# A change to a kernel

A Trainium2 kernel in Tile. Each change is traced through the code before it is run; then its result is given, and at the end why.

## The inputs

From the reference program:

~~~python
D_MODEL = 1024
BATCH = 1
SEQ = 256
DEPTH = 2
DEC_BATCH = 8
DEC_SEQ = 16
PAST_LEN = 512
CHUNK = 64
N_A_LAYERS = DEPTH // 2
N_B_LAYERS = DEPTH - N_A_LAYERS
SSM_EXPAND = 2
SSM_INNER = SSM_EXPAND * D_MODEL
SSM_HEAD_DIM = 64
SSM_HEADS = SSM_INNER // SSM_HEAD_DIM
SSM_STATE = 128
SSM_GROUPS = 8
SSM_HEADS_PER_GROUP = SSM_HEADS // SSM_GROUPS
CONV_WIDTH = 4
CONV_DIM = SSM_INNER + 2 * SSM_GROUPS * SSM_STATE
SSM_IN_DIM = SSM_INNER + CONV_DIM + SSM_HEADS
WINDOW = 128
WIN_CHUNKS = WINDOW // CHUNK
ATTN_HEADS = 16
KV_HEADS = 4
ATTN_HEAD_DIM = 64
Q_PER_KV = ATTN_HEADS // KV_HEADS
KV_DIM = KV_HEADS * ATTN_HEAD_DIM
PEER_HEADS = 8
PEER_NKEYS = 128
PEER_EXPERTS = PEER_NKEYS * PEER_NKEYS
PEER_QDIM = 256
PEER_HALF = PEER_QDIM // 2
PEER_TOPK = 16
PEER_TOKEN_BLOCK = 128
EPS = 1e-6
kernel_name = 'yoco_ssd_swa_sink_peer_stream_step'
~~~

The reference program's inputs, by name, type and shape:

~~~text
x_prompt: float32 [1, 256, 1024]
x_sample: float32 [8, 16, 1024]
state_ssm: float32 [1, 8, 32, 64, 128]
state_conv: float32 [1, 8, 3, 4096]
cache_k_win: float32 [8, 128, 4, 64]
cache_v_win: float32 [8, 128, 4, 64]
norm_mix: float32 [2, 1024]
norm_ffn: float32 [2, 1024]
norm_kv: float32 [1024]
norm_final: float32 [1024]
m_w_in: float32 [1, 1024, 6176]
m_conv_w: float32 [1, 4, 4096]
m_conv_b: float32 [1, 4096]
m_dt_bias: float32 [1, 32]
m_a_log: float32 [1, 32]
m_d_skip: float32 [1, 32]
m_norm: float32 [1, 2048]
m_w_out: float32 [1, 2048, 1024]
a_w_kv: float32 [1024, 512]
a_b_kv: float32 [512]
a_w_q: float32 [1, 1024, 1024]
a_b_q: float32 [1, 1024]
a_sinks: float32 [1, 16]
a_w_o: float32 [1, 1024, 1024]
a_b_o: float32 [1, 1024]
p_w_q: float32 [2, 1024, 2048]
p_sub_k1: float32 [2, 128, 128]
p_sub_k2: float32 [2, 128, 128]
p_u: float32 [2, 16384, 1024]
p_v: float32 [2, 16384, 1024]
~~~

## The kernel

This version passes the check below. Parts that the changes do not touch are left out, as marked.

~~~python
from contextlib import ExitStack, contextmanager
from itertools import chain
import concourse.bass as bass
import concourse.tile as tile
from concourse import mybir
from concourse.masks import make_identity
from concourse._compat import with_exitstack
F32 = mybir.dt.float32
F32R = mybir.dt.float32r
I32 = mybir.dt.int32
U32 = mybir.dt.uint32
BF16 = mybir.dt.bfloat16
F16 = mybir.dt.float16
AF = mybir.ActivationFunctionType
OP = mybir.AluOpType
AX = mybir.AxisListType
P = 128
D = 1024
KD = D // P
NB = 3
NP = 256
NT = NB * P
NSEQ = 8
HELD = (mybir.EngineType.PE, mybir.EngineType.DVE, mybir.EngineType.Activation)
TS = 16
# ... lines 26 to 29 left out
PH = 8
TOPK = 16
NKEY = 128
NEG = -1.0e30
# ... lines 34 to 58 left out
V_DUE = [82, 85, 90, 96, 103, 148, 156, 162, 167, 173, 178, 183, 188, 193, 199, 211,
# ... lines 60 to 62 left out
def encoder_step(ctx: ExitStack, tc: tile.TileContext, t_in, t_out):
# ... lines 64 to 66 left out
    def T(pl, shape, dt=F32, tag=None, bufs=None):
        n_names[0] += 1
        return pl.tile(shape, dt, tag=tag, name=f"{tag}_{n_names[0]}", **({} if bufs is None else {"bufs": bufs}))
    const = ctx.enter_context(tc.tile_pool(name="const", bufs=1))
# ... lines 71 to 74 left out
    pin = tc.keep_in_program_order
    @contextmanager
    def in_order(engines=HELD):
        traced = nc.cur_bb.bb.instructions
        n, last = len(traced), {}
        for i in traced:
            last[i.engine] = i
        kind = mybir.DependencyInfo(mybir.DependencyClass.NoSync, mybir.DependencyReason.DATA)
        yield
        for i in traced[n:]:
            if i.engine in engines:
                if i.engine in last:
                    tc.add_manual_dep(i, last[i.engine].name, kind, reason="in order")
                last[i.engine] = i
    def bank(shape):
        return T(psum, shape, F32, tag="bank", bufs=8)
# ... lines 91 to 94 left out
    ident = T(const, [P, P], F32, tag="ident")
    make_identity(nc, ident)
    ioh = T(const, [P, P], F16, tag="ioh")
    with tc.tile_pool(name="iota", bufs=1, side="right") as iota:
# ... lines 99 to 103 left out
    gcol = T(const, [P, 5, KD], F32, tag="gcol")
    sync.dma_start(gcol, t_in["g_cols"])
    same_q = T(const, [P, GR], F32, tag="same_q")
    T(const, [P, 24], F32, tag="fill")
    dve.tensor_reduce(same_q, ident.rearrange("p (q i) -> p q i", i=TG), axis=AX.X, op=OP.add)
    last_lo = [None]
    def split(hi, lo, raw, scale=None):
        hi32 = hi.bitcast(F32)
        if scale is None:
            act.copy(hi, raw)
            dve.tensor_tensor(lo, raw, hi32, op=OP.subtract)
        else:
            act.activation(hi, raw, AF.Copy, scale=scale)
            last_lo[0] = dve.scalar_tensor_tensor(lo, raw, scale, hi32, op0=OP.mult, op1=OP.subtract)
        return hi, lo
    more, turn_of = {}, {}
    def ring(n, dt, tag, bufs):
        if n == D and tag in more:
            pl, extra = more[tag]
            turn_of[tag] = (turn_of.get(tag, -1) + 1) % (bufs + extra)
            if turn_of[tag] >= bufs:
                return T(pl, [P, n], dt, tag=tag + "x", bufs=extra)
        return T(stream, [P, n], dt, tag=tag, bufs=bufs)
    def load_raw(src, n=D):
        raw = ring(n, F32, "raw", 4)
        sync.dma_start(raw, src)
        return raw
    def load_split(src, n=D):
        return split_raw(load_raw(src, n), n)
    def split_raw(raw, n=D):
        hi = ring(n, F32R, "hi", 2)
        lo = ring(n, F32R, "lo", 2)
        return split(hi, lo, raw)
    def gemm_cols(ps, wt, xhi, xlo, c0, c1):
        whi, wlo = wt
        for k in range(KD):
            s = slice(k * P, (k + 1) * P)
            pe.matmul(ps, whi[:, s], xhi[:, k, c0:c1], start=(k == 0), stop=False)
            pe.matmul(ps, whi[:, s], xlo[:, k, c0:c1], start=False, stop=False)
            pe.matmul(ps, wlo[:, s], xhi[:, k, c0:c1], start=False, stop=(k == KD - 1))
    def gemm_rows(accs, terms, first, last):
        for b, halves in enumerate(accs):
            n = halves[0].shape[-1]
            m = len(halves)
            for part in ([[hf] for hf in range(m)] if last else [range(m)]):
                for i, ((whi, wlo), xhi, xlo) in enumerate(terms):
                    st, sp = first and i == 0, last and i == len(terms) - 1
                    for x, w, s_, e_ in ((xhi(b), whi, st, False), (xhi(b), wlo, False, False), (xlo(b), whi, False, sp)):
                        for hf in part:
                            mm = pe.matmul(halves[hf], x, w[:, hf * n:(hf + 1) * n], start=s_, stop=e_)
                            if len(terms) > 1:
                                pin(mm)
    def gemm_row_loop(accs, terms):
        held, n = [], 0
        for term, more in terms:
# ... lines 159 to 162 left out
    class Norm:
# ... lines 164 to 168 left out
        def square(self, b, hf, out=None):
            act.activation(bank([P, 512]) if out is None else out, self.h[:, b, hf * 512:hf * 512 + 512], AF.Square,
                           scale=1.0 / 32, accum_out=self.s2[:, b, hf:hf + 1])
# ... lines 172 to 175 left out
        def scale(self, b, out, parts=1):
# ... lines 177 to 181 left out
        T(pl, [P, 56], F32, tag="fill")
    def open_h():
        hold["pool"] = tc.tile_pool(name="resid", bufs=1, side="right")
# ... lines 185 to 190 left out
    def mamba(h_src):
        with ExitStack() as c:
# ... lines 193 to 207 left out
            with tc.tile_pool(name="mxn", bufs=1) as xn_pool:
                xn = T(xn_pool, [P, NB, D], F32, tag="xn")
                nrm = Norm(h)
# ... lines 211 to 227 left out
            two = c.enter_context(tc.tile_pool(name="m2", bufs=2))
# ... lines 229 to 261 left out
            if True:
                def steps():
# ... lines 264 to 319 left out
                    pt = bank([P, P])
# ... lines 321 to 334 left out
                class Conv:
# ... lines 336 to 341 left out
                    def evict(self, ps):
# ... lines 343 to 348 left out
                        act.activation(self.cv[:, :CVW], xp[:, 0:CVW], AF.Identity, scale=convw[:, ci, 0:1],
                                       bias=convb[:, ci:ci + 1])
# ... lines 351 to 368 left out
                class Group:
# ... lines 370 to 485 left out
                    def fade_outer(self):
                        self.yo = T(two, [P, 2, 256], F32, tag="yo", bufs=1)
# ... lines 488 to 490 left out
                    def outputs(self, last=False):
                        if last:
# ... lines 493 to 500 left out
                    def add_outer(self):
                        for j in range(2):
                            for b in (1, 2):
                                pe.matmul(self.pY[j][:, b * P:(b + 1) * P], self.yo[:, b - 1, j * P:(j + 1) * P], ident,
                                          start=False, stop=(b == 2))
                    def gated(self, j):
                        if j == 0:
                            self.y = T(two, [P, 2, NT], F32, tag="y", bufs=1)
# ... lines 509 to 523 left out
                    def turn(self):
                        for j in range(2):
                            ct = 2 * self.g + j
                            split(yhi[:, ct], ylo[:, ct], self.y[:, j], scale=ng[:, ct:ct + 1])
# ... lines 528 to 532 left out
                    def s0_products(self, qs):
                        self.pss = {q: bank([P, 2, 256]) for q in qs}
                        for w in range(2):
                            for q in qs:
                                rows = slice(32 * q, 32 * q + 32)
                                pin(pe.matmul(self.pss[q][:, w], self.Bt[rows, 2 + w], self.xde[rows, 2],
                                              start=True, stop=True, tile_position=(32 * q, 0)))
                    def s0_sum(self):
                        for q, ps in self.pss.items():
# ... lines 542 to 556 left out
                next(st_)
# ... lines 558 to 560 left out
                next(st_, None)
# ... lines 562 to 583 left out
                for nm in ("k", "v"):
                    pin(pool.dma_start(t_out["sm_" + nm][:, 0:P - TS, :], t_in["cache_" + nm][:, TS:P, :]))
                raws = [load_raw(source(*tiles[i])) for i in range(2)]
                gs[2].fetch_ab()
                wt = split_raw(raws.pop(0))
                pend = None
                with in_order(HELD + (mybir.EngineType.Pool,)):
                    for i, (g, k) in enumerate(tiles):
                        c, p, nx = gs[g], gs[g - 1], gs[g + 1] if g + 1 < GROUPS else None
                        ps = bank([P, NT])
                        whi, wlo = wt
                        for kk in range(KD):
                            w = whi[:, kk * P:(kk + 1) * P]
                            pe.matmul(ps, w, xhi[:, kk], start=(kk == 0), stop=False)
                            pe.matmul(ps, w, xlo[:, kk], start=False, stop=False)
                        raws.append(load_raw(source(*tiles[i + 2]) if i + 2 < len(tiles)
# ... lines 600 to 602 left out
                        elif k == "x1" and nx:
                            nx.fetch_ab()
                        nhi, nlo = ring(D, F32R, "hi", 2), ring(D, F32R, "lo", 2)
                        raw = raws.pop(0)
                        act.copy(nhi, raw)
                        if pend and pend[0]:
                            pend[0].evict(pend[2])
                        elif pend:
# ... lines 611 to 616 left out
                        for kk in range(KD):
                            pe.matmul(ps, wlo[:, kk * P:(kk + 1) * P], xhi[:, kk], start=False, stop=(kk == KD - 1))
# ... lines 619 to 621 left out
                        dve.tensor_tensor(nlo, raw, nhi.bitcast(F32), op=OP.subtract)
# ... lines 623 to 627 left out
                        elif k == "c":
                            p.s0_fade()
                        elif k == "x0":
                            for j in range(2):
                                p.gated(j)
                        elif k == "x1":
# ... lines 634 to 636 left out
                        elif k == "z0":
                            p.s0_sum()
                        elif k == "z1":
# ... lines 640 to 647 left out
                        elif k == "x0":
                            c.spread()
                        elif k == "z1":
                            c.b_keep()
                        if k == "b":
                            c.BT = out = T(two, [P, NT], F32, tag="BT")
                        elif k == "c":
                            c.CT = out = T(two, [P, NT], F32, tag="CT")
                        elif k == "x0":
                            c.xs = T(two, [P, 2, NT], F32, tag="xs", bufs=1)
                        elif k == "z0":
                            c.zs = T(two, [P, 2, NT], F32, tag="zs", bufs=1)
                        if k[0] == "x":
                            out = c.xs[:, int(k[1])]
                        elif k[0] == "z":
# ... lines 663 to 669 left out
                        elif k == "c":
                            p.add_outer()
                        elif k == "x1":
                            p.s0_products(range(4))
                        elif k == "z0":
                            c.pairs()
                            c.b_turn()
                        else:
                            for b in range(NB):
                                c.x_turn(b)
                    act.activation(pend[1], pend[2], AF.Silu)
                    for b in range(NB):
                        gs[-1].x_scale(b)
                ready = [wt, split_raw(raws.pop(0))]
                last = gs[-1]
                accs = [[bank([P, 512]) for _ in range(2)] for _ in range(NB)]
                psq = []
                def out_terms():
                    for ct in range(16):
                        if ct == 2:
                            last.states()
                            last.outputs(True)
                        elif ct == 4:
                            last.finish()
                        elif ct == 5:
                            last.turn()
                        elif ct == 7:
                            last.carry(2)
                        elif ct == 9:
                            psq.append(bank([P, NB]))
                            for b in range(NB):
                                pe.matmul(psq[0][:, b:b + 1], ssq[:, b * P:(b + 1) * P], ones1[:, 0:1], start=True, stop=True)
                            last.store()
                            sync.dma_start(t_out["convs"], cst)
                        yield (ready[ct] if ct < 2 else load_split(t_in["w_out"][ct * P:(ct + 1) * P, :]),
                               lambda b, ct=ct: yhi[:, ct, b * P:(b + 1) * P],
                               lambda b, ct=ct: ylo[:, ct, b * P:(b + 1) * P]), 15 - ct
                gemm_row_loop(accs, out_terms())
                ry = T(small, [P, NB], F32, tag="ry")
                dve.tensor_scalar(ry, psq[0], 1.0 / INNER, EPS, op0=OP.mult, op1=OP.add)
                rs = T(small, [P, NB], F32, tag="rs")
                pool.tensor_tensor(rs, ry, mhalf, op=OP.pow)
                def add(b, hf):
                    hh = h[:, b, hf * 512:(hf + 1) * 512]
                    dve.scalar_tensor_tensor(hh, accs[b][hf], rs[:, b:b + 1], hh, op0=OP.mult, op1=OP.add)
                hold["add"] = add
    def attention():
        with ExitStack() as c:
            one = c.enter_context(tc.tile_pool(name="a1", bufs=1))
            two = c.enter_context(tc.tile_pool(name="a2", bufs=2))
            T(two, [P, 32], F32, tag="fill", bufs=1)
            h = hold["h"]
            bq = T(one, [P, 8], F32, tag="bq")
            bkv = T(one, [P, 512], F32, tag="bkv")
            snk = T(one, [P, 16], F32, tag="snk")
            nsnk = T(one, [P, 16], F32, tag="nsnk")
            snks = T(one, [P, 2], F32, tag="snks")
            nsnks = T(one, [P, 2], F32, tag="nsnks")
            T(one, [P, 8], F32, tag="fill")
            ck = T(one, [64, NSEQ, 4, P], F32, tag="ck")
            cv = T(one, [P, NSEQ, 256], F32, tag="cv")
            bo = T(one, [P, D], F32, tag="bo")
            def constants():
                def row(t, src):
                    pin(pool.dma_start(t, bass.AP(tensor=src.tensor, offset=src.offset, ap=[[0, P], [1, t.shape[-1]]])))
                pin(pool.dma_start(bq, t_in["b_q"]))
                row(bkv, t_in["b_kv"])
                row(snk, t_in["sinks"])
                pin(pool.dma_start(snks, t_in["sinks_s"]))
                pin(pool.dma_start(ck, t_in["ckT"]))
# ... lines 740 to 754 stand in the diff
                    pool.memset(maskS[:, s, P + s * TS:P + (s + 1) * TS], 0.0)
            oT = T(c.enter_context(tc.tile_pool(name="ao", bufs=1)), [P, 8, NT], F32, tag="oT")
            one = c.enter_context(tc.tile_pool(name="a4", bufs=1))
            qT = T(one, [P, 8, NT], F32, tag="qT")
            kv = T(one, [P, NB, 512], F32, tag="kv")
            qs = T(one, [64, NSEQ, 4, 4, TS], F32, tag="qs")
            kT = T(one, [P, 4, NT], F32, tag="kT")
            xpool = c.enter_context(tc.tile_pool(name="ax", bufs=1))
            kctx = tc.tile_pool(name="akx", bufs=1)
            kpool = kctx.__enter__()
            xn = oT.rearrange("p c t -> p (c t)").rearrange("p (b d) -> p b d", d=D)
            ends, nrm = hold.pop("end")
# ... lines 767 to 772 stand in the diff
                    if k not in turned:
                        turned[k] = bank([P, NT])
                    for b in bs:
                        pe.transpose(turned[k][:, b * P:(b + 1) * P], xn[:, b, k * P:(k + 1) * P], ident)
            with in_order():
# ... lines 778 to 901 stand in the diff
                        dve.tensor_copy(pT, pt)
                    else:
                        act.copy(pT, pt)
                    PT[u].append(pT)
            def values(u):
                kind, i, n = u
                pT = PT.pop(u)
                if kind == "p":
                    po = bank([P, 2, P])
                    nkb = (1, 2)[i]
# ... lines 912 to 919 stand in the diff
                    for s in range(2):
                        for h2 in range(2):
                            vs = slice((2 * n + h2) * 64, (2 * n + h2) * 64 + 64)
                            for kb in range(2):
                                v = cv[:, 2 * i + s, vs] if kb == 0 else kv[:, 2, 256 + vs.start:256 + vs.stop]
# ... lines 925 to 932 stand in the diff
            todo = []
            for n in range(4):
# ... lines 935 to 979 stand in the diff
            hold["add"] = add
    def peer(l):
        with ExitStack() as c:
            one = c.enter_context(tc.tile_pool(name="p1", bufs=1))
            eidU = T(one, [P, GR, TG], I32, tag="eidU")
            gU = T(one, [P, TG], F32, tag="gU")
            cU = T(one, [P, TG], F32, tag="cU")
            e1T = T(one, [P, NP, 2], F16, tag="e1T")
            e2T = T(one, [P, NP, 2], F16, tag="e2T")
            g2 = T(one, [P, NP, 2, 2], F16, tag="g2")
            gT = T(one, [P, P], F32, tag="gT")
            eidT = T(one, [P, P], I32, tag="eidT")
            HE = NKEY // 2
            gpools = [c.enter_context(tc.tile_pool(name="pg0", bufs=1))]
            G = [T(gpools[0], [P, HE, NP], F32, tag="G0"), None]
            qp0 = tc.tile_pool(name="pq0", bufs=1)
            qpool0 = qp0.__enter__()
            qp = tc.tile_pool(name="pq", bufs=1)
            qpool = qp.__enter__()
            gap = lambda n, i: T(qpool, [P, n // 4], F32, tag=f"gap{i}")
            sk = T(qpool0, [P, 2, P], F32, tag="sk")
            sync.dma_start(sk, t_in["sub_k"][l])
            qTp = T(qpool0, [P, 2 * PH, NP], F32, tag="qTp")
            gap(192, 0)
            qhi = T(qpool, [P, KD, NT], F32R, tag="qhi")
            qlo = T(qpool, [P, KD, NT], F32R, tag="qlo")
            gap(64, 1)
            grow = G[0][:, HE - 4:].rearrange("p e t -> p (e t)")
            src = t_in["ffn_rows"][l]
            sync.dma_start(grow, bass.AP(tensor=src.tensor, offset=src.offset, ap=[[0, P], [1, D]]))
            h = hold["h"]
            add = hold.pop("add")
            xn = [qTp[:, 4 * b:4 * b + 4].rearrange("p c t -> p (c t)") for b in range(NB)]
            lent = tc.tile_pool(name="pe0", bufs=1)
            lpool = lent.__enter__()
            more.update(hi=(lpool, 1), lo=(lpool, 1))
            turn_of.update(hi=1, lo=1)
            raws = [load_raw(t_in["p_w_q"][l, ct]) for ct in range(2)]
            nrm = Norm(h)
            def sums(b, hf):
                add(b, hf)
                nrm.square(b, hf, xn[b][:, hf * 512:hf * 512 + 512])
            turned = {}
            def turn(ks, bs):
                for k in ks:
                    if k not in turned:
                        turned[k] = bank([P, NT])
                    for b in bs:
                        pe.transpose(turned[k][:, b * P:(b + 1) * P], xn[b][:, k * P:(k + 1) * P], ident)
            spill = T(dram, [P, NB, D], F32, tag=f"hd{l}")
            with in_order():
                wq = [split_raw(raws[0])]
                sums(0, 0)
                sums(0, 1)
                sums(1, 0)
                nrm.rstd(0)
                nrm.scale(0, xn[0])
                sums(1, 1)
                sums(2, 0)
                nrm.rstd(1)
                sums(2, 1)
                nrm.scale(1, xn[1])
                nrm.rstd(2)
                nrm.scale(2, xn[2], 2)
                for b in range(2):
                    turn(range(6), [b])
# ... lines 1046 to 1048 left out
            xfctx = tc.tile_pool(name="pxf", bufs=1, side="right")
            xfpool = xfctx.__enter__()
            xf = T(xfpool, [P, KD, NP], F32, tag="xf")
            fill(xfpool)
            def exact(k):
                act.activation(xf[:, k], turned[k][:, :NP], AF.Copy, scale=gcol[:, 2 + l, k:k + 1])
            def ready(k):
                return split(qhi[:, k], qlo[:, k], turned[k], scale=gcol[:, 2 + l, k:k + 1])
            with in_order():
                turn(range(6), [2])
                ahead = [bank([P, NT]) for _ in range(2)]
                hi1 = ring(D, F32R, "hi", 2)
                lo1 = ring(D, F32R, "lo", 2)
                act.copy(hi1, raws[1])
                for k in range(KD):
# ... lines 1064 to 1067 left out
                    pe.matmul(ahead[0], wq[0][0][:, ks], qhi[:, k], start=(k == 0), stop=False)
                    pe.matmul(ahead[1], hi1[:, ks], qhi[:, k], start=(k == 0), stop=False)
                    pe.matmul(ahead[0], wq[0][0][:, ks], qlo[:, k], start=False, stop=False)
                    pe.matmul(ahead[1], hi1[:, ks], qlo[:, k], start=False, stop=False)
                    pe.matmul(ahead[0], wq[0][1][:, ks], qhi[:, k], start=False, stop=(k == KD - 1))
                    if k in (1, 2):
                        turn([k + 5], range(NB))
                for k in range(2, KD):
                    exact(k)
                dve.tensor_tensor(lo1, raws[1], hi1.bitcast(F32), op=OP.subtract)
                for k in range(KD):
                    pe.matmul(ahead[1], lo1[:, k * P:(k + 1) * P], qhi[:, k], start=False, stop=(k == KD - 1))
                wq.append(load_split(t_in["p_w_q"][l, 2]))
# ... lines 1081 to 1094 left out
            VS, CI, IX, ES = {}, {}, {}, {}
# ... lines 1096 to 1099 left out
            def top16(vals, idx, src):
                tmp = T(qpool, list(src.shape), F32, tag=f"tk{src.shape[-1]}", bufs=2)
# ... lines 1102 to 1106 left out
            def route(b, hd, q1, q2):
# ... lines 1108 to 1116 left out
                for i in range(2):
                    top16(v[:, i], IX[b][:, i, hd], ps[:, i])
                    yield
                cand = T(qpool, [P, NCAND], F32, tag="cand", bufs=2)
                for c0, i0, i1, n in ((0, 0, 2, 16), (32, 2, 8, 8), (80, 8, 16, 1)):
                    m = i1 - i0
                    dve.tensor_tensor(cand[:, c0:c0 + m * n].rearrange("p (a b) -> p a b", b=n),
# ... lines 1124 to 1126 left out
                yield
            def decode(b, hs):
# ... lines 1129 to 1144 left out
                dve.tensor_tensor(ij[:, 1], p, m, op=OP.subtract)
                yield
# ... lines 1147 to 1153 left out
                yield
# ... lines 1155 to 1157 left out
                yield
# ... lines 1159 to 1163 left out
                yield
            def group(tok, g):
                return tok.rearrange("p (c g r) -> p g c r", c=4, g=GR)[:, g]
            def route_end(b):
                vs = VS[b]
                g = T(qpool, [P, PH, TOPK], F32, tag="gate", bufs=1)
                dve.tensor_tensor(g, vs, vs[:, :, 0:1].to_broadcast([P, PH, TOPK]), op=OP.subtract)
                act.activation(g, g, AF.Exp)
                den = T(qpool, [P, PH], F32, tag="gden", bufs=1)
                dve.tensor_reduce(den, g, axis=AX.X, op=OP.add)
                dve.reciprocal(den, den)
                dve.tensor_tensor(g, g, den.unsqueeze(2).to_broadcast([P, PH, TOPK]), op=OP.mult)
                es = [ES[b][:, 0], ES[b][:, 1]]
                if b == 2:
                    dve.tensor_scalar(es[0], es[0], float(NKEY), float(l * NKEY * NKEY), op0=OP.mult, op1=OP.add)
                    dve.tensor_tensor(es[0], es[0], es[1], op=OP.add)
                for _ in range(DELAY[b == 2]):
                    yield
                rest = gT if b == 2 else T(qpool, [P, P], F32, tag="gcols")
                srcs = [(g, rest)]
                srcs += ([(es[0], eidT)] if b == 2 else
                         [(es[0], e1T[:, b * P:(b + 1) * P]), (es[1], e2T[:, b * P:(b + 1) * P])])
                ps = bank([P, 3, P])
                for i, (s_, d_) in enumerate(srcs):
                    pin(pe.transpose(ps[:, i], s_.rearrange("p h k -> p (h k)"), ident))
                for i, (s_, d_) in enumerate(srcs):
                    twice = len(d_.shape) == 3
                    dve.tensor_copy(d_, ps[:, i].unsqueeze(2).to_broadcast([P, P, 2]) if twice else ps[:, i])
                if b == 2:
# ... lines 1193 to 1197 left out
                    for _ in range(DELAY[1]):
                        yield
                    pu = bank([P, GR + 1, TG])
                    for g_ in range(GR + 1):
                        for q in range(GR):
                            pin(pe.matmul(pu[:, g_], lay[:, g_], ident[:, q * TG:(q + 1) * TG],
# ... lines 1204 to 1206 left out
                yield
                if b < 2:
                    bs = slice(b * P, (b + 1) * P)
                    dve.tensor_scalar(g2[:, bs, 0], rest.unsqueeze(2).to_broadcast([P, P, 2]), GSCALE, None, op0=OP.mult)
                    dve.scalar_tensor_tensor(rest, rest, GSCALE, g2[:, bs, 0, 0], op0=OP.mult, op1=OP.subtract)
                    dve.tensor_copy(g2[:, bs, 1], rest.unsqueeze(2).to_broadcast([P, P, 2]))
            def routing(b, query):
                for hd in range(PH):
                    while query(hd) is None:
                        yield
                    yield from route(b, hd, *query(hd))
                    if hd % 4 == 3:
                        yield from decode(b, slice(hd - 3, hd + 1))
                yield from route_end(b)
            def pull(gen, n):
                for _ in range(n):
                    if next(gen, gen) is gen:
                        return False
                return True
            qs = []
            sample = routing(2, lambda hd: qs[2 * hd:2 * hd + 2] if len(qs) > 2 * hd + 1 else None)
            def prompt_query(b):
                return lambda hd: ([qTp[:, 2 * hd + i, b * P:(b + 1) * P] for i in range(2)]
                                   if len(qs) > 2 * hd + 1 else None)
            prompt = chain(routing(0, prompt_query(0)), routing(1, prompt_query(1)))
            for ct in range(2 * PH):
                if ct < 2:
                    ps = ahead[ct]
                else:
                    ps = bank([P, NT])
                    gemm_cols(ps, wq[1] if ct == 2 else load_split(t_in["p_w_q"][l, ct]), qhi, qlo, 0, NT)
                qs.append(T(qpool, [P, P], F32, tag="qs", bufs=4))
                act.copy(qs[ct], ps[:, NP:])
                act.copy(qTp[:, ct], ps[:, :NP])
                pull(sample, 2)
                if ct >= EARLY[0]:
# ... lines 1243 to 1245 left out
            def gather(tile_, tab, idx):
                pool.indirect_dma_start(out=tile_, out_offset=None, in_=tab,
                                        in_offset=bass.IndirectOffsetOnAxis(ap=idx, axis=0))
                return tile_
            def fetch_u(k):
                if k < P:
                    g, j = divmod(k, TG)
                    extra = k % 4 == 3 and k >= more.get("u", P)
                    tile_ = T(lpool, [P, D], F32, tag="gathx", bufs=1) if extra else T(one, [P, D], F32, tag="gath", bufs=3)
                    urows[k] = gather(tile_, t_in["p_u"], eidU[:, g, j:j + 1])
            def fetch_v(n, s):
                half, e = slot = tuple(v_slot(n, s))
                taken[slot] = 2 * NKEY + HE
                room[0] -= 1
                tile_ = G[half][:, e:e + 4].rearrange("p e t -> p (e t)")
# ... lines 1261 to 1278 left out
            def u_item(k):
# ... lines 1280 to 1284 left out
                tile_ = urows.pop(k)
# ... lines 1286 to 1400 left out
            accs, tail = [], []
# ... lines 1402 to 1456 left out
            def quads(s):
# ... lines 1458 to 1460 left out
                first = 4 * sum(d < 2 * HE for d in V_DUE)
# ... lines 1462 to 1500 left out
            gpools.append(c.enter_context(tc.tile_pool(name="pg1", bufs=1)))
# ... lines 1502 to 1513 left out
            for e2 in range(HE):
                if mult:
                    w_mult(*mult.pop())
                nxt = u_weights(HE + e2 + 1) if e2 < HE - 1 else v_weights(0)
# ... lines 1518 to 1535 left out
            lpool = (lent := tc.tile_pool(name="pe1", bufs=1, side="right")).__enter__()
# ... lines 1537 to 1542 left out
            for e2 in range(2 * HE):
# ... lines 1544 to 1564 left out
                if e2 == AHEAD - 1:
# ... lines 1566 to 1568 left out
                    nrm = Norm(h)
# ... lines 1570 to 1577 left out
    def final():
        with tc.tile_pool(name="f0", bufs=1) as low, tc.tile_pool(name="f1", bufs=1) as one:
# ... lines 1580 to 1582 left out
            ends, nrm = hold.pop("end")
# ... lines 1584 to 1679 left out
    t_in = {k: nc.dram_tensor(f"in_{k}", v.shape, _mybir.dt.from_np(v.dtype), kind="ExternalInput").ap()
            for k, v in arrays.items()}
# ... lines 1682 to 1686 left out
~~~

## The check

Each version is built for the chip and then run in the instruction-level simulator with its race detector on. The run must end, and the outputs must be finite and agree with the reference within bounds. A version can fail by a data race, a semaphore race, a deadlock, NaN or inf, wrong values, a read of memory that it has not written, or a refusal by the build. The simulator fills memory that was never written with NaN and refuses most reads of bytes that still belong to an earlier tile. Tile gives a tile its slot at its first write; tiles of one tag take their slots in the order in which the code first writes them, while other ready work may be reordered; a deadlock over slots is found when the kernel is built.

## Change 1, to the kernel above

~~~diff
--- before.py
+++ after.py
@@ -740,15 +740,8 @@
                 pin(pool.dma_start(cv, t_in["cache_v"].rearrange("s k d -> k s d")))
                 row(bo, t_in["b_o"])
             idb = T(one, [P, P], BF16, tag="idb")
-            mask0 = T(one, [P, 2, P], BF16, tag="mask0")
-            mask1 = T(one, [P, 2, NP], BF16, tag="mask1")
             maskS = T(one, [P, NSEQ, NP], BF16, tag="maskS")
             def masked():
-                pool.memset(mask0, 0.0)
-                pool.memset(mask0[0:64, :, 64:128], NEG)
-                pool.memset(mask1, 0.0)
-                pool.memset(mask1[0:64, :, 192:256], NEG)
-                pool.memset(mask1[64:128, :, 0:64], NEG)
                 pool.memset(maskS[:, :, 0:P], 0.0)
                 pool.memset(maskS[:, :, P:], NEG)
                 for s in range(NSEQ):
@@ -767,6 +760,17 @@
             khi, klo = [T(kpool, [P, KD, NT], F32R, tag="xhi0"), T(kpool, [P, KD, NT], F32R, tag="xlo0")]
             qhi, qlo = [T(xpool, [P, KD, NT], F32R, tag="xhi1"), T(xpool, [P, KD, NT], F32R, tag="xlo1")]
             kw = {0: load_raw(t_in["w_kv"][0:P, :], 512)}
+            stream_of = [t_in["w_q"][ct] for ct in range(8)] + [t_in["w_o"][ct * P:(ct + 1) * P, :]
+                                                               for ct in (0, 1, 2, 3, 0, 1, 2, 3, 4, 5, 6, 7)]
+            ahead_, wts = [], []
+            def load_ahead(n):
+                while stream_of and len(ahead_) < n:
+                    ahead_.append(load_raw(stream_of.pop(0)))
+            def step_weights():
+                load_ahead(2)
+                if ahead_:
+                    wts.append(split_raw(ahead_.pop(0)))
+                    load_ahead(2)
             turned = {}
             def turn(ks, bs):
                 for k in ks:
@@ -778,124 +782,159 @@
                 nrm.scale(2, xn[:, 2])
                 nrm.rstd(0)
                 ends(1, 0)
-                hi0 = ring(512, F32R, "hi", 2)
-                lo0 = ring(512, F32R, "lo", 2)
-                act.copy(hi0, kw[0])
                 ends(1, 1)
                 nrm.scale(0, xn[:, 0])
                 nrm.rstd(1)
-                dve.tensor_tensor(lo0, kw[0], hi0.bitcast(F32), op=OP.subtract)
                 nrm.scale(1, xn[:, 1], 2)
+                hi0 = ring(512, F32R, "hi", 2)
+                lo0 = ring(512, F32R, "lo", 2)
+                split(hi0, lo0, kw[0])
                 for b, n in ((2, 3), (0, 2), (1, 1)):
                     for _ in range(n):
                         turn(range(5), [b])
                 wt = hi0, lo0
                 accs = [[bank([P, 512])] for _ in range(NB)]
+                def kv_part(k):
+                    return split(khi[:, k], klo[:, k], turned[k], scale=gcol[:, 4, k:k + 1])
+                def q_part(k):
+                    return split(qhi[:, k], qlo[:, k], turned[k], scale=gcol[:, 1, k:k + 1])
+                kv_part(0)
                 for k in range(KD):
-                    split(khi[:, k], klo[:, k], turned[k], scale=gcol[:, 4, k:k + 1])
-                    nxt = load_split(t_in["w_kv"][(k + 1) * P:(k + 2) * P, :], 512) if k < KD - 1 else None
                     if k:
-                        split(qhi[:, k - 1], qlo[:, k - 1], turned[k - 1], scale=gcol[:, 1, k - 1:k])
+                        q_part(k - 1)
+                    if k < KD - 1:
+                        nxt = load_split(t_in["w_kv"][(k + 1) * P:(k + 2) * P, :], 512)
+                        kv_part(k + 1)
+                    else:
+                        q_part(k)
+                        step_weights()
                     gemm_rows(accs, [(wt, lambda b: khi[:, k, b * P:(b + 1) * P], lambda b: klo[:, k, b * P:(b + 1) * P])],
                               k == 0, k == KD - 1)
                     wt = nxt
                     if 1 <= k < 4:
                         turn([k + 4], DONE)
-                split(qhi[:, KD - 1], qlo[:, KD - 1], turned[KD - 1], scale=gcol[:, 1, KD - 1:KD])
+                def q_tile(ct):
+                    whi, wlo = wts.pop(0)
+                    ps = bank([P, NT])
+                    for k in range(KD):
+                        w = whi[:, k * P:(k + 1) * P]
+                        pe.matmul(ps, w, qhi[:, k], start=(k == 0), stop=False)
+                        pe.matmul(ps, w, qlo[:, k], start=False, stop=False)
+                    yield
+                    for k in range(KD):
+                        pe.matmul(ps, wlo[:, k * P:(k + 1) * P], qhi[:, k], start=False, stop=(k == KD - 1))
+                    q_out.append((ct, ps))
+                    yield
+                def q_evict():
+                    while q_out:
+                        ct, ps = q_out.pop(0)
+                        act.activation(qT[:, ct], ps, AF.Identity, bias=bq[:, ct:ct + 1])
+                        n, g2 = divmod(ct, 2)
+                        for half in range(2):
+                            dve.tensor_copy(qs[:, :, n, 2 * g2 + half],
+                                            qT[64 * half:64 * half + 64, ct, NP:].rearrange("p (s t) -> p s t", t=TS))
+                def k_turn(n):
+                    ps = bank([P, NT])
+                    for r2 in range(2):
+                        for b in range(NB):
+                            pe.matmul(ps[64 * r2:64 * r2 + 64, b * P:(b + 1) * P], kv[:, b, n * 64:(n + 1) * 64], ident,
+                                      start=True, stop=True)
+                    return ps
+                q_out = []
+                for _ in q_tile(0):
+                    pass
+                for b in range(NB):
+                    dve.tensor_tensor(kv[:, b], accs[b][0], bkv, op=OP.add)
+                step_weights()
                 dve.tensor_copy(idb, ident)
+                dve.tensor_scalar(nsnk, snk, -1.0, None, op0=OP.mult)
+                dve.tensor_scalar(nsnks, snks, -1.0, None, op0=OP.mult)
+                q_evict()
+                pk = k_turn(0)
+                act.copy(kT[:, 0], pk)
+                for _ in q_tile(1):
+                    pass
+                step_weights()
+                q_evict()
+                for n in range(1, 4):
+                    pk = k_turn(n)
+                    act.copy(kT[:, n], pk)
             with tc.issue_after(nrm.last.ins):
                 masked()
                 constants()
             kctx.__exit__(None, None, None)
-            def q_tile(ct):
-                ps = bank([P, NT])
-                gemm_cols(ps, load_split(t_in["w_q"][ct]), qhi, qlo, 0, NT)
-                act.activation(qT[:, ct], ps, AF.Identity, bias=bq[:, ct:ct + 1])
-                n, g2 = divmod(ct, 2)
-                for half in range(2):
-                    dve.tensor_copy(qs[:, :, n, 2 * g2 + half],
-                                    qT[64 * half:64 * half + 64, ct, NP:].rearrange("p (s t) -> p s t", t=TS))
-            q_tile(0)
-            q_tile(1)
-            for b in range(NB):
-                dve.tensor_tensor(kv[:, b], accs[b][0], bkv, op=OP.add)
-            dve.tensor_scalar(nsnk, snk, -1.0, None, op0=OP.mult)
-            dve.tensor_scalar(nsnks, snks, -1.0, None, op0=OP.mult)
-            for n in range(4):
-                ps = bank([P, NT])
-                for r2 in range(2):
-                    for b in range(NB):
-                        pe.matmul(ps[64 * r2:64 * r2 + 64, b * P:(b + 1) * P], kv[:, b, n * 64:(n + 1) * 64], ident,
-                                  start=True, stop=True)
-                act.copy(kT[:, n], ps)
             pool.dma_start(t_out["pr_k"], kv[:, 1, 0:256])
             pool.dma_start(t_out["pr_v"], kv[:, 1, 256:512])
             for i, nm in enumerate(("k", "v")):
                 for s in range(NSEQ):
                     pool.dma_start(t_out["sm_" + nm][s, P - TS:P, :],
                                    kv[s * TS:(s + 1) * TS, 2, i * 256:(i + 1) * 256])
-            P_, PT, SC = {}, {}, {}
-            LAG = 2
-            def masks(u):
+            SM, PT, live = {}, {}, {}
+            def scores(u):
                 kind, i, n = u
                 if kind == "p":
-                    m = (mask0, mask1)[i]
-                    SC[u] = [bank(m.shape) for _ in range(2)]
-                else:
-                    m = maskS[:, 2 * i:2 * i + 2]
-                    SC[u] = [bank([P, 2, NP])]
-                for ps in SC[u]:
-                    pin(pe.matmul(ps, idb, m, start=True, stop=False))
-            def scores(u):
-                kind, i, n = u
-                pss = SC.pop(u)
-                if kind == "p":
                     nk = (P, NP)[i]
+                    pss = [bank([P, 2, nk]) for _ in range(2)]
                     for j in range(2):
                         for par in range(2):
                             hf = slice(64 * par, 64 * par + 64)
-                            pin(pe.matmul(pss[par][:, j], qT[hf, 2 * n + j, i * P:(i + 1) * P], kT[hf, n, 0:nk],
-                                          start=False, stop=(j == 1)))
+                            pe.matmul(pss[par][:, j], qT[hf, 2 * n + j, i * P:(i + 1) * P], kT[hf, n, 0:nk],
+                                      start=True, stop=True)
                     sink, nsink = (t[:, 4 * n:4 * n + 4].rearrange("p (j r) -> p r j", r=2) for t in (snk, nsnk))
                 else:
                     nk = NP
+                    pss = [bank([P, 2, NP])]
+                    pe.matmul(pss[0], idb, maskS[:, 2 * i:2 * i + 2], start=True, stop=False)
                     for s in range(2):
                         for part in range(2):
                             for h2 in range(2):
                                 lhs = qs[:, 2 * i + s, 2 * n + h2].rearrange("p g t -> p (g t)")
                                 k_ = kT[0:64, 2 * n + h2, NP:] if part else ck[:, 2 * i + s, 2 * n + h2]
-                                pin(pe.matmul(pss[0][64 * h2:64 * h2 + 64, s, part * P:part * P + P], lhs, k_,
-                                              start=False, stop=(s + part == 2)))
+                                pe.matmul(pss[0][64 * h2:64 * h2 + 64, s, part * P:part * P + P], lhs, k_,
+                                          start=False, stop=(s + part == 2))
                     sink, nsink = (t[:, n:n + 1].unsqueeze(2).to_broadcast([P, 1, 2]) for t in (snks, nsnks))
+                live[u] = pss, nk, sink, nsink
+            def largest(u):
+                kind, i, n = u
+                pss, nk, sink, nsink = live[u]
                 m = len(pss)
                 nm, es, den = [T(two, [P, 2, 2], F32, tag=nm_, bufs=4)[:, :m] for nm_ in ("nm", "es", "den")]
                 for q, ps in enumerate(pss):
+                    if kind == "p":
+                        dve.memset(ps[0:64, :, nk - 64:nk], NEG)
+                        if i:
+                            dve.memset(ps[64:128, :, 0:64], NEG)
                     dve.tensor_reduce(nm[:, q], ps, axis=AX.X, op=OP.max)
                 dve.scalar_tensor_tensor(nm, nm, -0.125, nsink, op0=OP.mult, op1=OP.min)
                 dve.tensor_tensor(es, sink, nm, op=OP.add)
-                act.activation(es, es, AF.Exp)
+                live[u] = pss, nk, nm, es, den
+            def exps(u):
+                pss, nk, nm, es, den = live[u]
                 sms = []
                 for q, ps in enumerate(pss):
-                    sm = T(two, [P, 512], F32, tag="sm", bufs=2 * (LAG + 2))[:, :2 * nk].rearrange(
-                        "p (n k) -> p n k", k=nk)
+                    sm = T(two, [P, 512], F32, tag="sm", bufs=8)[:, :2 * nk].rearrange("p (n k) -> p n k", k=nk)
                     for j in range(2):
                         act.activation(sm[:, j], ps[:, j], AF.Exp, bias=nm[:, q, j:j + 1], scale=0.125,
                                        accum_out=den[:, q, j:j + 1])
                     sms.append(sm)
+                act.activation(es, es, AF.Exp)
+                live[u] = sms, es, den
+            def shares(u):
+                sms, es, den = live.pop(u)
                 dve.tensor_tensor(den, den, es, op=OP.add)
                 dve.reciprocal(den, den)
                 for q, sm in enumerate(sms):
                     for j in range(2):
                         dve.tensor_scalar(sm[:, j], sm[:, j], den[:, q, j:j + 1], None, op0=OP.mult)
-                P_[u] = sms
+                SM[u] = sms
             def transposes(u):
                 PT[u] = []
-                for q, sm in enumerate(P_.pop(u)):
+                for q, sm in enumerate(SM.pop(u)):
                     nkb = sm.shape[2] // P
                     pt = bank([P, 2, nkb, P])
                     for j in range(2):
                         for kb in range(nkb):
-                            pin(pe.transpose(pt[:, j, kb], sm[:, j, kb * P:(kb + 1) * P], ident))
+                            pe.transpose(pt[:, j, kb], sm[:, j, kb * P:(kb + 1) * P], ident)
                     pT = T(two, [P, 512], F32, tag="pT", bufs=4)[:, :2 * nkb * P].rearrange(
                         "p (n k q) -> p n k q", k=nkb, q=P)
                     if q or u[0] == "s":
@@ -912,8 +951,8 @@
                     for j in range(2):
                         for kb in range(nkb):
                             for h2 in range(2):
-                                pin(pe.matmul(po[64 * h2:64 * h2 + 64, j], kv[:, kb, 256 + n * 64:256 + (n + 1) * 64],
-                                              pT[h2][:, j, kb], start=(kb == 0), stop=(kb == nkb - 1)))
+                                pe.matmul(po[64 * h2:64 * h2 + 64, j], kv[:, kb, 256 + n * 64:256 + (n + 1) * 64],
+                                          pT[h2][:, j, kb], start=(kb == 0), stop=(kb == nkb - 1))
                     act.copy(oT[:, 2 * n:2 * n + 2, i * P:(i + 1) * P], po)
                 else:
                     po = bank([P, 2, 2, 2, TS])
@@ -925,8 +964,7 @@
                                 for g2 in range(2):
                                     rhs = pT[0][:, s, kb, 64 * h2:64 * h2 + 64].rearrange(
                                         "p (a b t) -> p b a t", b=2, t=TS)[:, g2]
-                                    pin(pe.matmul(po[64 * g2:64 * g2 + 64, s, h2], v, rhs, start=(kb == 0),
-                                                  stop=(kb == 1)))
+                                    pe.matmul(po[64 * g2:64 * g2 + 64, s, h2], v, rhs, start=(kb == 0), stop=(kb == 1))
                     for s in range(2):
                         t0 = NP + (2 * i + s) * TS
                         act.copy(oT[:, 4 * n:4 * n + 4, t0:t0 + TS], po[:, s].rearrange("p n a t -> p (n a) t"))
@@ -935,45 +973,68 @@
                 todo += [("p", b, n) for b in range(2)]
                 if n % 2:
                     todo += [("s", s, n // 2) for s in range(NSEQ // 2)]
+            N = len(todo)
             q_at = {0: 2, 1: 3, 3: 4, 5: 5, 7: 6, 8: 7}
+            o_at = {N - 4: [0], N - 3: [1], N - 2: [2], N - 1: [3], N: [0, 1], N + 1: [2], N + 2: [3]}
             late = c.enter_context(tc.tile_pool(name="a3", bufs=1))
             ohi = T(late, [P, 8, NT], F32R, tag="ohi")
             olo = T(late, [P, 8, NT], F32R, tag="olo")
+            extra = c.enter_context(tc.tile_pool(name="a5", bufs=1))
+            more.update(hi=(extra, 1), lo=(extra, 1))
+            turn_of.update(hi=1, lo=1)
             accs = []
-            def out_split(ct):
-                split(ohi[:, ct], olo[:, ct], oT[:, ct])
-            def out_term(ct):
-                return (load_split(t_in["w_o"][ct * P:(ct + 1) * P, :]),
-                        lambda b: ohi[:, ct, b * P:(b + 1) * P], lambda b: olo[:, ct, b * P:(b + 1) * P])
-            first = len(todo) - 4
-            for i in range(len(todo) + LAG + 1):
-                if i in (5, 6, 7):
-                    pin(dve.tensor_tensor(h[:, i - 5], h[:, i - 5], bo, op=OP.add))
-                if i < len(todo):
-                    masks(todo[i])
-                if 0 <= i - LAG < len(todo):
-                    transposes(todo[i - LAG])
-                if i < len(todo):
-                    scores(todo[i])
-                if 0 <= i - LAG - 1 < len(todo):
-                    values(todo[i - LAG - 1])
-                if i in q_at:
-                    q_tile(q_at[i])
-                if i == first - 1:
-                    accs += [[bank([P, 512]) for _ in range(2)] for _ in range(2)]
-                if 0 <= i - first < 4:
-                    ct = i - first
-                    out_split(ct)
-                    gemm_rows(accs, [out_term(ct)], ct == 0, False)
-            accs.append([bank([P, 512]) for _ in range(2)])
-            for ct in range(4, 8):
-                out_split(ct)
-            shift = lambda term: (term[0], lambda b: term[1](b + 2), lambda b: term[2](b + 2))
-            for ct in range(4):
-                gemm_rows(accs[2:], [shift(out_term(ct))], ct == 0, False)
-            gemm_rows(accs, [out_term(4)], False, False)
-            gemm_rows(accs, [out_term(5)], False, False)
-            gemm_rows(accs, [out_term(6), out_term(7)], False, True)
+            def out_split(ct, c0=0, c1=NT):
+                split(ohi[:, ct, c0:c1], olo[:, ct, c0:c1], oT[:, ct, c0:c1])
+            def out_term(ct, b0=0):
+                return (wts.pop(0), lambda b: ohi[:, ct, (b0 + b) * P:(b0 + b + 1) * P],
+                        lambda b: olo[:, ct, (b0 + b) * P:(b0 + b + 1) * P])
+            with in_order():
+                for i in range(N + 3):
+                    q_evict()
+                    if 0 <= i - 1 < N:
+                        shares(todo[i - 1])
+                    if 0 <= i - 2 < N:
+                        transposes(todo[i - 2])
+                    if i < N:
+                        scores(todo[i])
+                    if i in q_at:
+                        tile_ = q_tile(q_at[i])
+                        next(tile_)
+                    if i < N:
+                        largest(todo[i])
+                    if i == N - 4:
+                        accs += [[bank([P, 512]) for _ in range(2)] for _ in range(2)]
+                    if i == N:
+                        accs.append([bank([P, 512]) for _ in range(2)])
+                    if i < N:
+                        exps(todo[i])
+                    for ct in o_at.get(i, ())[:1]:
+                        lo_ = i >= N
+                        gemm_rows(accs[2:] if lo_ else accs[:2], [out_term(ct, 2 * lo_)], ct == 0, False)
+                        step_weights()
+                    if 0 <= i - 3 < N:
+                        values(todo[i - 3])
+                    for ct in o_at.get(i, ())[1:]:
+                        gemm_rows(accs[2:], [out_term(ct, 2)], False, False)
+                        step_weights()
+                    if i in q_at:
+                        next(tile_)
+                        step_weights()
+                    if i in (5, 6, 7):
+                        dve.tensor_tensor(h[:, i - 5], h[:, i - 5], bo, op=OP.add)
+                    if N - 5 <= i < N - 1:
+                        out_split(i - (N - 5))
+                    elif N - 1 <= i < N + 1:
+                        for ct in (4, 5) if i == N - 1 else (6, 7):
+                            out_split(ct, 0, NP)
+                for ct in range(4, 8):
+                    out_split(ct, NP, NT)
+                step_weights()
+                for ct in (4, 5):
+                    gemm_rows(accs, [out_term(ct)], False, False)
+                    step_weights()
+                gemm_rows(accs, [out_term(6), out_term(7)], False, True)
+                more.clear()
             def add(b, hf):
                 hh = h[:, b, hf * 512:(hf + 1) * 512]
                 dve.tensor_tensor(hh, hh, accs[b][hf], op=OP.add)
~~~

### Trace

1. Inventory, in diff order.
 - Hunk 1 drops `mask0` and `mask1` and their Pool memsets. `maskS` and `masked()` remain.
 - Hunk 2 adds `stream_of` (8 `w_q` tiles and 12 `w_o` tiles), `load_ahead`, `step_weights` and the list `wts`, using tags raw, hi and lo.
 - Hunk 3 reorders the K/V projection splits. It moves q tiles 0 and 1, the `bkv` add, `nsnk`/`nsnks` and the `kT` turns into the `with in_order():` block. It splits softmax into `scores`, `largest`, `exps` and `shares`, and replaces the prompt mask matmuls by `dve.memset` into PSUM.
 - Hunks 4 and 5 drop pins around the value matmuls.
 - Hunk 6 puts the main loop under `in_order()`, adds pool `a5` for one extra hi and one extra lo slot, and schedules `w_o` terms through `o_at`.

2. Prompt masks. The old masks put NEG at rows 0:64, columns 64:128 (i=0), and at rows 0:64, columns 192:256 plus rows 64:128, columns 0:64 (i=1). The new code has `dve.memset(ps[0:64, :, nk - 64:nk], NEG)` with nk=128 or 256, and for i=1 `dve.memset(ps[64:128, :, 0:64], NEG)`. The regions are equal. The output is fp32 in PSUM, which VectorE may write. After `exp(0.125*NEG + nm)` these entries are 0, as before.

3. Does `start=True` on both j of one bank lose data? By the Trainium skill's PSUM page, `first_mm` clears bits, not data, and neither j is accumulated onto later. Both products stay. par 0 and par 1 use different row tiles, but they write `pss[0]` and `pss[1]`, which are separate banks. The "s" kind still opens with `pe.matmul(pss[0], idb, maskS[...], start=True, stop=False)` over the whole bank, then adds with `start=False`.

4. K/V loop. `kv_part(0)` precedes the loop. At k=0, w_kv tile 1 is loaded and `kv_part(1)` runs. At k=1, `q_part(0)` and `kv_part(2)` run, then the gemm and `turn([5])`. At k=7, `q_part(6)`, `q_part(7)` and `step_weights()` run, and the gemm uses the tile loaded at k=6. Banks: `turned` 0..4 plus 3 accumulators make 8. Tile `turned[5]` takes the bank of `turned[0]`, whose last reader `q_part(0)` comes earlier. At k=2 and k=3 the same holds for `turned[1]` and `turned[2]`. No cycle appears here.

5. Is `wts` ever empty or in the wrong order? Three `step_weights()` calls in the first block supply q0, q1 and q2. Six in the main loop, after q2..q7, supply q3..q7 and w_o 0. N = 8 prompt + 8 sample = 16, so `o_at` is {12:[0], 13:[1], 14:[2], 15:[3], 16:[0,1], 17:[2], 18:[3]}. That makes 8 pops and 8 steps, bringing the calls to 17. Three more supply tiles 5, 6 and 7 in the tail. The total is 20, equal to `len(stream_of)`, with tiles 0,1,2,3,0,1,2,3,4,...,7 in the order consumed.

6. Now the moved reads. Each needs a writer in traced order. Inside the first `with in_order():` block, after `for _ in q_tile(0)`, stands
 `dve.tensor_tensor(kv[:, b], accs[b][0], bkv, op=OP.add)`,
 then
 `dve.tensor_scalar(nsnk, snk, -1.0, None, op0=OP.mult)` and `dve.tensor_scalar(nsnks, snks, ...)`,
 then `q_evict()` with `act.activation(qT[:, ct], ps, AF.Identity, bias=bq[:, ct:ct + 1])`.
 Who writes `bkv`, `snk`, `snks` and `bq`? Only `constants()`: `pin(pool.dma_start(bq, t_in["b_q"]))`, `row(bkv, ...)`, `row(snk, ...)`, `pin(pool.dma_start(snks, ...))`.

7. Where is `constants()` called? The only call is
 `with tc.issue_after(nrm.last.ins): masked(); constants()`,
 at the same indentation as `with in_order():`, therefore after the whole block. In the earlier version the block read none of these tiles; its tail was only `dve.tensor_copy(idb, ident)`, and q tiles, `bkv` add and `nsnk` all followed `constants()`. The change moved the readers above the call and left the call in place. Every line from the definition of `constants` to the call is printed, through the kernel and the hunks, so no unseen earlier call is possible there.

8. Could `issue_after` place the loads earlier in effect? It adds a NoSync edge from each traced instruction to `nrm.last` on that instruction's engine. It moves no trace position and adds no read-after-write edge. Dependencies come from access history in traced order, so the reader of `bkv` sees no writer, and the later DMA becomes a write after a read. The semaphores therefore make the DMA wait for the reader, or leave the reader with a tile that has no first write at all.

9. Could the bytes hold the right data otherwise? Pool `a1` is opened in `attention()`, and `bkv` is a fresh tile of that pool, [P, 512] fp32. Nothing else fills it under that name. The bytes are either unwritten or belong to tiles of the closed earlier layer. Both are forbidden reads. The same holds for `snk`, `snks` and `bq`, four tiles in all, on every schedule.

10. Other new readers. `ident` and `gcol` are written long before. `maskS` and `ck` are read first in the main loop, after `constants()` and `masked()`. `h + bo` at i=5..7 also follows. `idb` is written in the block. These hold.

11. Main loop banks at the tail. At i=12 the first four output accumulators are live, leaving 4. At i=16 two more come. `values(13)` runs at i=16 and `transposes(14)` needs one bank at a time ("s" units), as do the scores of the last four, all "s" (n=3). That leaves 2 banks for a transpose and a `po`, each released by its copy. No cycle is evident.

12. Space: `a5` adds 8 KiB per partition and the two masks return 1.5 KiB. The total cannot be formed from the printed lines, so nothing is concluded from it.

13. Weighing. Mask regions, stream order and bank counts stand. The certain fault is the read of `bkv`, `snk`, `snks` and `bq` ahead of `constants()` in traced order. It does not depend on the schedule and is met early in attention. It should show as a read of memory never written, or still another tile's. If the builder itself rejected a read of a tile with no slot, the cause would be the same. NaN in an output would be only a later sign of it.

Verdict before the run: it reads memory that it has not written, or goes out of bounds (chance of passing: 3 in 100).

### Result

The version read memory that it had not written, or went out of bounds.

~~~text
RuntimeError: Attempt to read data for sbuf tensor bkv_2535_15176 (id: 2071) accessed memory that's potentially conflicting with
  - eidU_614_3731 (line 69, id: 417)
  - gU_615_3732 (line 69, id: 418)
  - cU_616_3733 (line 69, id: 419)
  - e1T_617_3734 (line 69, 
~~~

## Trying a fix

Steps 6 to 9 found it: `bkv_2535_15176` (id 2071) is the `bkv` read before `constants()`, and `eidU`, `gU`, `cU` and `e1T` are `peer` tiles whose bytes it meets. The message is cut after `e1T`. The repair moves the call above all four readers.

~~~diff
--- before.py
+++ after.py
@@ -787,4 +787,7 @@
                 nrm.rstd(1)
                 nrm.scale(1, xn[:, 1], 2)
+                with tc.issue_after(nrm.last.ins):
+                    masked()
+                    constants()
                 hi0 = ring(512, F32R, "hi", 2)
                 lo0 = ring(512, F32R, "lo", 2)
@@ -860,7 +863,4 @@
                     pk = k_turn(n)
                     act.copy(kT[:, n], pk)
-            with tc.issue_after(nrm.last.ins):
-                masked()
-                constants()
             kctx.__exit__(None, None, None)
             pool.dma_start(t_out["pr_k"], kv[:, 1, 0:256])
~~~

The loads of `bq`, `bkv`, `snk` and `snks` now precede their readers, so those wait for the DMAs. All `nrm` calls of the block stand above, so `nrm.last` should be unchanged; `HELD` excludes Pool, so no edge of `in_order()` binds the loads. No tile or space is added. The risk is a fault in the main loop that the early stop hid; a moderate one. Chance of passing: 83 in 100.

The patched version passed the check.

The patched version passed, which confirms, in the simulator, the order of `constants()` before its four readers; it was not run on a chip. The patch cures the fault: each read now waits for its load. Only the `issue_after` block with `masked()` and `constants()` moved, so no part of the change is given up. The two edits were tested together. That `nrm.last` stays the same follows from the printed lines: all `nrm` calls of the block stand above both places of the call.

## Why change 1 failed

Tile derives dependencies from tile accesses in traced order, so outside a loop they make a read wait, of the writes to its tile, only for those traced before it; a load traced later can at most wait for the read. Before the change the four readers stood after the call of `constants()`, which protected them. A chip would be harmed too: the code orders no load before the add, so stale bytes would enter K and V (not run).

The trace in hindsight. The trace's forecast was right. Step 7 decided it, with step 6 listing the four tiles and step 9 predicting that another tile's bytes might be read. A small false statement: step 7 says the earlier block's "tail was only `dve.tensor_copy(idb, ident)`"; `split(qhi[:, KD - 1], ...)` stood just before it, and neither reads the four tiles. Recounts hold: 20 streamed tiles, 16 units, 8 banks in the K/V loop, 2 banks left at i=16, 8 KiB added against 1.5 KiB returned. That change 1 was built and reached the simulator already settles the open doubts on space and on a slot cycle. Step 12 drew no conclusion because the total rests on left-out lines.

To carry over. When a reader or a writer of a tile is moved, find for each read the traced write whose value it needs, including loads hidden in a helper such as `constants()`, and check that this write is traced before the read; a NoSync ordering edge does not supply that write.
